# A change to a kernel

A Trainium2 kernel in Tile. Each change is traced through the code before it is run; then its result is given, and at the end why.

## The inputs

From the reference program:

~~~python
D_MODEL = 2048
BATCH = 1
SEQ = 256
DEPTH = 2
HEAD_DIM = 128
ROPE_THETA = 10000.0
BLOCK_Q = 128
EPS = 1e-6
NEG_INF = -1e30
A_HEADS = 8
A_KV_HEADS = 2
IDX_HEADS = 16
IDX_DIM = 128
IDX_TOPK = 256
CONV_CH = 1024
CONV_WIDTH = 31
C_HEADS = 8
N_BRANCH = 3
A_WIDTH = A_HEADS * HEAD_DIM
A_KV_WIDTH = A_KV_HEADS * HEAD_DIM
C_WIDTH = C_HEADS * HEAD_DIM
SPLITS = (A_WIDTH, A_KV_WIDTH, A_KV_WIDTH, A_WIDTH,
          IDX_HEADS * IDX_DIM, IDX_DIM, IDX_HEADS,
          2 * CONV_CH, CONV_CH,
          C_WIDTH, C_WIDTH, C_WIDTH, C_WIDTH,
          N_BRANCH * D_MODEL)
IN_WIDTH = sum(SPLITS)
kernel_name = "hybrid_dsa_conformer_stickbreak_block"
_drawn_inputs = setup_inputs
def setup_inputs(seed: int = 0) -> dict:
    key = jax.random.key(seed)
    ks = jax.random.split(key, 14)
    f32 = jnp.float32
    nrm = lambda k, shape, scale: jax.random.normal(k, shape, f32) * scale
    return {
        "x": nrm(ks[0], (BATCH, SEQ, D_MODEL), 1.0),
        "norm_w": 1.0 + nrm(ks[1], (DEPTH, D_MODEL), 0.02),
        "w_in": nrm(ks[2], (DEPTH, D_MODEL, IN_WIDTH), D_MODEL ** -0.5),
        "conv_w": nrm(ks[3], (DEPTH, CONV_WIDTH, 1, CONV_CH), CONV_WIDTH ** -0.5),
        "conv_b": nrm(ks[4], (DEPTH, CONV_CH), 0.01),
        "conv_ln_w": 1.0 + nrm(ks[5], (DEPTH, CONV_CH), 0.02),
        "conv_ln_b": nrm(ks[6], (DEPTH, CONV_CH), 0.01),
        "w_a_out": nrm(ks[7], (DEPTH, A_WIDTH, D_MODEL), A_WIDTH ** -0.5),
        "w_b_out": nrm(ks[8], (DEPTH, CONV_CH, D_MODEL), CONV_CH ** -0.5),
        "w_c_out": nrm(ks[9], (DEPTH, C_WIDTH, D_MODEL), C_WIDTH ** -0.5),
        "w_out": nrm(ks[10], (DEPTH, D_MODEL, D_MODEL), (2.0 * D_MODEL) ** -0.5),
        "final_norm_w": 1.0 + nrm(ks[11], (D_MODEL,), 0.02),
    }
def setup_inputs(seed=0):
    import zlib
    import numpy as np
    out = dict(_drawn_inputs(seed))
    spreads = {}
    factors = {'norm_w': 4.499, 'conv_b': 8.0, 'conv_ln_w': 8.0, 'conv_ln_b': 8.0, 'final_norm_w': 2.91}
    for name, (base, spread) in spreads.items():
        noise = np.random.default_rng([zlib.crc32(name.encode()), seed]).standard_normal(out[name].shape)
        drawn = base * np.exp(spread * noise) if base else spread * noise
        out[name] = __import__('jax').numpy.asarray(drawn.astype(out[name].dtype))
    for name, factor in factors.items():
        out[name] = (out[name] * factor).astype(out[name].dtype)
    return out
~~~

## The kernel

This version passes the check below. Parts that the changes do not touch are left out, as marked.

~~~python
from contextlib import ExitStack, contextmanager, nullcontext
from functools import partial
import concourse.bass as bass
import concourse.tile as tile
from concourse import mybir
from concourse._compat import with_exitstack
F32 = mybir.dt.float32
F32R = mybir.dt.float32r
AF = mybir.ActivationFunctionType
ALU = mybir.AluOpType
AX = mybir.AxisListType
P = 128
S = 256
NT = S // P
D = 2048
KD = D // P
CW = 1024
KC = CW // P
DEPTH = 2
NH = 8
NIH = 16
TOPK = 64
TAPS = 31
# ... lines 24 to 30 stand in the diff
EPS = 1e-6
NEG = -1e30
TAKEN = -3e38
# ... lines 34 to 38 left out
O_QC, O_KC, O_VC, O_ZC, O_G = 7824, 8848, 9872, 10896, 11920
P_CW, P_CB, P_LW, P_LB, P_END = 0, 248, 256, 264, 272
C_NW, C_ID, C_ONE, C_CB, C_SM, C_UP, C_COS, C_SIN, C_PR = (
# ... lines 42 to 44 left out
def trunk(ctx: ExitStack, tc: tile.TileContext, x, w_in, xt, w_a, w_b, w_c, w_out,
          fnw, consts, out):
    nc = tc.nc
    cp = ctx.enter_context(tc.tile_pool(name="consts", bufs=1))
    wp = ctx.enter_context(tc.tile_pool(name="weights", bufs=1))
    sp = ctx.enter_context(tc.tile_pool(name="slots", bufs=1))
    tp = ctx.enter_context(tc.tile_pool(name="temps", bufs=1))
    dp = ctx.enter_context(tc.tile_pool(name="scratch", bufs=1, space=bass.MemoryType.DRAM))
    ap = ctx.enter_context(tc.tile_pool(name="acc", bufs=2, space=bass.MemoryType.PSUM))
    mp = ctx.enter_context(tc.tile_pool(name="mm", bufs=2, space=bass.MemoryType.PSUM))
# ... lines 55 to 62 left out
    x0n = cp.tile([P, C_ID + S], F32, name="x0n")
    idle = tp.tile([P, P], F32, tag="dg", bufs=1, name="idle")
    nc.vector.memset(idle, 0.0)
    eps = cp.tile([P, 1], F32, name="eps")
    nc.vector.memset(eps, EPS)
# ... lines 68 to 73 stand in the diff
    smask2 = heads(cst[:, C_SM:C_SM + P], 2)
    cos1, sin1 = cst[:, C_COS:C_COS + S], cst[:, C_SIN:C_SIN + S]
    cos2, sin2 = heads(cos1, 2), heads(sin1, 2)
    uid = [0]
    def nm(s):
        uid[0] += 1
        return f"{s}_{uid[0]}"
    def slot(dt=F32):
        return sp.tile([P, KC, S], dt, tag="s8", bufs=13, name=nm("s8"))
    def big():
        return [slot(), slot()]
    def at(b, k):
        return b[k // KC][:, k % KC, :]
    def parts(n):
        return [slot(F32R).rearrange("p (k w) t -> p k w t", w=2) for _ in range(n // 4)]
    class Lazy(list):
        def __init__(self, n, make):
            super().__init__([None] * n)
            self.make = make
# ... lines 93 to 102 left out
    def split_at(b, k, n, src, ts=slice(0, S)):
        split(hi(b, k, n, ts), lo(b, k, n, ts), src)
    def mm_tile():
        return mp.tile([P, 1024], F32, tag="mm", name=nm("mm"))
    def acc_tile():
        return ap.tile([P, 512], F32, tag="acc", bufs=4, name=nm("acc"))
    def t4():
        return tp.tile([P, 1024], F32, tag="t4", bufs=4, name=nm("t4"))
    def ev():
        return tp.tile([P, 512], F32, tag="ev", bufs=3, name=nm("ev"))
    def small(w=16, bufs=8):
        return tp.tile([P, w], F32, tag=f"sm{w}", bufs=bufs, name=nm("sm"))
    waiting = []
# ... lines 116 to 122 left out
    pending = []
# ... lines 124 to 127 left out
    def step_on(e):
        with behind():
            try:
                e[0] = count[0] + next(e[1])
            except StopIteration:
                pending.remove(e)
# ... lines 134 to 150 left out
    def drain(after):
        if hold[0]:
            return
        while waiting and waiting[0][0] <= 0:
            with issue_after(after.ins):
                for f in waiting.pop(0)[1]:
                    f()
            break
        for it in waiting:
            it[0] -= 1
    def flush():
        with issue_after(newest_parts[1].ins):
            while waiting:
                for f in waiting.pop(0)[1]:
# ... lines 165 to 167 left out
    def load_unit(w, k0, kn, segs, dst=None):
        n = sum(c for _, c in segs)
        raw = wp.tile([P, kn, n], F32, tag="raw", bufs=RAWS, name=nm("raw"))
        if dst is None:
            dst = (wp.tile([P, kn, n], F32R, tag=t, bufs=3, name=nm(t)) for t in ("wh", "wl"))
        count[0] += 1
        with tc.high_priority():
            o = 0
            for c0, c in segs:
# ... lines 177 to 180 left out
                else:
                    with queued():
                        dma = nc.sync.dma_start(raw[:, :, o:o + c], src)
# ... lines 184 to 187 left out
                with queued():
                    first[0] = nc.sync.dma_start(cst, consts)
        return (raw, *dst)
# ... lines 191 to 200 stand in the diff
        low(u)
        return u[1:]
    def mult(o, lhsT, rhs, start, stop):
        newest[0] = nc.tensor.matmul(o, lhsT, rhs, start=start, stop=stop, skip_group_check=True)
        return newest[0]
    def chunk_T(w, c0, n, act, nk):
        nf = n // P
        acc = [acc_tile() for _ in range(nf)]
        ku = min(8, 1024 // n)
        for k0 in range(0, nk, ku):
# ... lines 211 to 216 left out
            for k in range(ku):
                for f in range(nf):
                    mm = mult(acc[f][:, :S], wl[:, k, f * P:(f + 1) * P], hi(act, k0 + k)[:, 0, :],
# ... lines 220 to 237 left out
    def turned(srcs, use, later=LATER, tmp=None):
        n = len(srcs)
        if tmp is None:
            tmp = tp.tile([P, n * 512], F32, tag="zt", bufs=1, name=nm("zt"))
        c = srcs[0].shape[1]
        z = away([v.rearrange("p (k e) -> p k e", e=P) for v in srcs], tmp[:, :n * c])
        def rest():
            y = tp.tile([P, n * 512], F32, tag="zy", bufs=1, name=nm("zy"))
            y = y[:, :n * c].rearrange("p (u k i) -> p u k i", u=n * 4, i=32)
            back(z, y)
            yield later - 2
            yield from use(y)
        pending.append([count[0] + 2, rest()])
# ... lines 251 to 254 left out
    def chunk_F(w, c0, act, nk, use, later=LATER):
# ... lines 256 to 267 left out
    def chunk_first(act, units, accs=None, ks=(0, KD)):
        acc = accs or token_accs()
        for k0 in range(*ks, 2):
# ... lines 271 to 274 left out
            for m, (n, (k, w_)) in enumerate(order):
                if between and m == (at or [len(ks)])[0]:
                    between()
                j, i = ((0, 0), (0, 1), (1, 0))[n]
                for t in range(NT):
                    mm = mult(acc[t], part(act, i, k, 1, slice(t * P, (t + 1) * P))[:, 0, :], w_[j],
# ... lines 281 to 292 stand in the diff
        return [acc_tile() for _ in range(NT)]
    def wide_accs():
        mm = mm_tile()
        return [mm[:, t * 512:(t + 1) * 512] for t in range(NT)]
    def chunk_N(w, segs, act, nk, ku=2, accs=None, ks=None):
        n = sum(c for _, c in segs)
        if accs is None:
            accs = token_accs()
        for k0 in range(*(ks or (0, nk)), ku):
            background(token_products(accs, n, unit(w, k0, ku, segs), act, k0, ku, nk, range(NT)))
        return accs
    def pieces(n):
        v = tp.tile([P, 512], F32R, tag="ev", bufs=3, name=nm("ev"))
        return v[:, :n], v[:, 256:256 + n]
    class Step:
        def __init__(self, load, mm, cost=1.0, late=False):
            self.load, self.mm, self.cost, self.late = load, mm, cost, late
            self.raw = self.parts = None
            self.events = []
        def at(self, offset, f, early=False):
            self.events.append((offset, early, f))
# ... lines 314 to 321 stand in the diff
        st = Step(lambda: raw_unit(w, k0, c0), None)
        def mm(w_):
            for i, j in ((0, 0), (1, 0), (0, 1)):
                for t, bank in enumerate(banks()):
                    for k in range(2):
                        a = part(act, i, k0 + k, 1, slice(t * P, (t + 1) * P))[:, 0, :]
                        m = mult(bank, a, w_[j][:, k, :], start and i + j + k == 0, stop and j == 1 and k == 1)
            return m
        st.mm = mm
        return st
    def once(make):
        kept = []
        def get():
            if not kept:
                kept.append(make())
            return kept[0]
        return get
    def chunk_steps(w, c0, act, nk, done, banks=None, ks=None, delay=1):
        banks = once(banks or token_accs)
        ks = ks or range(0, nk, 2)
        steps = [plain(w, k0, c0, act, banks, k0 == ks[0], k0 == ks[-1]) for k0 in ks]
# ... lines 343 to 349 stand in the diff
                if n not in banks:
                    banks[n] = acc_tile()
                return banks[n]
# ... lines 353 to 373 stand in the diff
            def product(name, a, k0, t, to, start, load, late=False):
                for h in range(2):
                    def mm(w_, h=h):
                        for i, j in ((0, 0), (1, 0), (0, 1)):
                            for k in range(2):
                                m = mult(bank(to), part(a, i, k0 + h * 2 + k, 1, slice(t * P, (t + 1) * P))[:, 0, :],
                                         w_[j][:, k, :], start and h + i + j + k == 0, False)
                        return m
                    self.steps[name, h] = Step(partial(load, h), mm, 0.5, late)
# ... lines 383 to 411 stand in the diff
        lists = {n: list(v) for n, v in named.items() if isinstance(v, list)}
        out = []
        for word in spec.split():
            n, _, many = word.partition("*")
            if n in lists:
                for _ in range(int(many or 1)):
                    out.append(lists[n].pop(0))
            else:
                g, p = n.split(".")
                out += [named[g][p, h] for h in range(2)] if len(p) == 2 else [named[g][p[:2], "ab".index(p[2])]]
        assert not any(lists.values()), {n: len(v) for n, v in lists.items()}
        return out
    def run(steps, extra=()):
        n = len(steps)
        events = {}
        for i, st in enumerate(steps):
            for off, early, f in st.events:
                events.setdefault((max(i + off, -PARTS), early), []).append(f)
# ... lines 430 to 448 stand in the diff
            mm = steps[s].mm(steps[s].parts[1:])
            for f in events.pop((s, False), ()):
                f()
            background(mm)
        for key in sorted(events):
            for f in events[key]:
                f()
        return [st.parts for st in steps[n:]]
    def rsqrt_mean(ssum, n, buf=None):
        w_ = ssum.shape[-1]
# ... lines 459 to 461 left out
        with tc.high_priority(offset=URGENT):
# ... lines 463 to 472 left out
    def diag_cols(r):
        h, l = pair(S)
        with tc.high_priority(offset=URGENT):
            for t in range(NT):
                ts, rt = slice(t * P, (t + 1) * P), r[:, t:t + 1]
# ... lines 478 to 484 left out
        return tuple(tp.tile([P, n], F32R, tag=t, bufs=1, name=nm(t)) for t in ("ph", "pl"))
# ... lines 486 to 496 left out
    def rope(acc, *dsts):
# ... lines 498 to 500 left out
        with tc.high_priority():
# ... lines 502 to 507 left out
            for dst in dsts:
                two = isinstance(dst, tuple)
# ... lines 510 to 528 left out
    def gate(c0, o, b, w, hx, done=None):
        for k in range(0, KC, 4):
            chunk_F(w, c0 + k * P, hx, KD, partial(gate_use, k, o, b, (lambda k=k: done.count(k // 4) < NT) if done is not None else None),
                    LATER + 2 if k else LATER - 1)
# ... lines 533 to 539 left out
    def x_squares(xc, ssq, q, ts, offset=URGENT):
        n = xc[0].shape[-1]
        sq = ev()
        with tc.high_priority(offset=offset):
            for xt, t in zip(xc, ts):
                nc.scalar.activation(sq[:, :n], xt, AF.Square, accum_out=ssq[:, t, q:q + 1])
    def x_parts_F(xn, k, nw, y):
# ... lines 547 to 553 left out
        with tc.high_priority(offset=URGENT):
            nc.vector.reduce_sum(s, ssq, axis=AX.X)
        return s
    x1 = dp.tile([NT, P, D], F32, name="x1")
    def next_x():
        return Lazy(KD // KC, slot), Lazy(KD // 4, lambda: parts(4)[0])
    xn = next_x()
    def load_x(k, n=2):
        with tc.high_priority(offset=URGENT), queued():
            first[0] = nc.sync.dma_start(xn[0][k // KC][:, k % KC:k % KC + n, :], xt[:, C_ID + k * S:C_ID + (k + n) * S].rearrange("p (k t) -> p k t", t=S))
    with tc.high_priority(offset=URGENT), queued():
        first[0] = nc.sync.dma_start(x0n, xt[:, :C_ID + S])
# ... lines 566 to 573 stand in the diff
        hx = parts(KD)
        xT, ux = xn
        rb = tp.tile([P, S], F32, tag="rb", bufs=1, name=nm("rb"))
        seg = [[(O_UG, 512)], [(O_UA, 512)]]
        with tc.manual_schedule(engines={nc.vector.engine}), ExitStack() as order:
            def scale_x(i):
                k = i * 2
                xs = xT[k // KC][:, k % KC:k % KC + 2, :]
                if layer:
# ... lines 583 to 633 left out
            def next_unit(k0):
                _, wh, wl = ready.pop(0)
# ... lines 636 to 683 left out
            def start_0(k0):
                if k0 == 0:
# ... lines 686 to 695 left out
                    raw, wh, wl = u = loaded.pop(0)
# ... lines 697 to 736 left out
            if layer == 0:
                ga, ua = both = token_accs(), token_accs()
# ... lines 739 to 742 left out
            else:
                order.close()
                ga, ua = both = token_accs(), token_accs()
# ... lines 746 to 789 left out
        def use_i(h, e, y, qi=qi, qi0=qi0, indexed=indexed):
# ... lines 791 to 797 left out
            nc.scalar.copy(s[64:128], e[0:64])
# ... lines 799 to 803 left out
            nc.vector.tensor_add(e[:, :, TOPK:], e[:, :, TOPK:], s[:, :, TOPK:])
            split(*(v[:, h:h + 4, :] for v in qi), e[:, :, TOPK:])
            indexed.append(h)
# ... lines 807 to 814 stand in the diff
            yield from rope_F(kiT, y)
            split(*ki, kiT)
        def key_index_values():
            a = chunk_N(w, [(O_KI, P + NIH), (O_VA, 256)], hx, KD)
            turned([v[:, :P] for v in a], use_ki, LATER - 3)
            for t in range(NT):
                with tc.high_priority():
                    split(va[0][:, t, :], va[1][:, t, :], a[t][:, P + NIH:P + NIH + 256])
# ... lines 823 to 829 left out
        for h in range(0, NIH, 4):
            if h == NIH - 4:
                key_index_values()
            acc = token_accs()
            low_ = mm_tile().rearrange("p (f t) -> p f t", f=4)[:, :, :S - TOPK]
            for k0 in range(0, KD, 2):
                wh, wl = unit(w, k0, 2, [(O_QI + h * P, 512)])
                for k in range(2):
                    kk = k0 + k
                    for i in range(2):
                        mult(acc[0], part(hx, i, kk, 1, slice(P, S))[:, 0, :], wh[:, k, :], kk + i == 0,
                             kk == KD - 1 and i == 1)
                    mult(acc[1], hq[:, kk, :], wh[:, k, :], kk == 0, kk == KD - 1)
                for k in range(2):
                    kk = k0 + k
                    for f in range(4):
                        mm = mult(low_[:, f, :], wl[:, k, f * P:(f + 1) * P], hi(hx, kk)[:, 0, TOPK:],
                                  kk == 0 and f % 2 == 0, kk == KD - 1)
                background(mm)
            e = t4()[:, :4 * (S - TOPK)].rearrange("p (k t) -> p k t", k=4)
# ... lines 850 to 856 stand in the diff
        bias = {}
        def choose(sc, bs, cb, rows):
            for _ in range(TOPK // 8):
                m8 = small(8)[rows, :]
                nc.vector.max(m8, sc)
                nc.vector.match_replace(sc, m8, sc, TAKEN)
            nc.vector.tensor_scalar(bs, sc, -2e38, NEG, op0=ALU.is_gt, op1=ALU.mult)
            nc.vector.tensor_tensor(bs, bs, cb, op=ALU.min)
        def index_first(qi0=qi0, kiT=kiT, wi2=wi2, bias=bias, indexed=indexed):
# ... lines 866 to 873 stand in the diff
                                 start=True, stop=True)
            rl = t4()
            nc.scalar.activation(rl, ps, AF.Relu)
            for i in range(NIH // 2):
                r_ = rl[:, i * P:(i + 1) * P]
                if i == 0:
                    nc.vector.tensor_scalar(sc, r_, wi2[:, :1], None, op0=ALU.mult)
                else:
                    nc.vector.scalar_tensor_tensor(sc, r_, wi2[:, i:i + 1], sc, op0=ALU.mult, op1=ALU.add)
            yield 4
            up = slice(TOPK, P)
            nc.scalar.copy(bs[up, :P], sc[:TOPK, :])
            nc.vector.tensor_add(sc[up, :], sc[up, :], bs[up, :P])
            nc.vector.tensor_add(sc[up, :], sc[up, :], cb[up, :])
            choose(sc[up, :], bs[up, :P], cb[up, :], up)
            nc.vector.tensor_copy(bs[:TOPK, :P], cb[:TOPK, :])
            bias[0] = bs
        def index(qi=qi, ki=ki, wi=wi, bias=bias, indexed=indexed):
# ... lines 892 to 899 stand in the diff
                    hd = g * 4 + q
                    for n, (i, j) in enumerate(((0, 0), (0, 1), (1, 0))):
                        nc.tensor.matmul(ps[:, q * S:(q + 1) * S], qi[i][:, hd, :], ki[j][:, 0, :],
                                         start=n == 0, stop=n == 2)
                rl = t4()
                nc.scalar.activation(rl, ps, AF.Relu)
                for q in range(4):
                    hd = g * 4 + q
                    nc.vector.scalar_tensor_tensor(sc, rl[:, q * S:(q + 1) * S], wi[:, hd:hd + 1],
# ... lines 909 to 922 left out
        qcT = slot()
        def use_q(h, y, qcT=qcT):
# ... lines 925 to 929 left out
        def attend(t, cs, qaT=qaT, roped=roped, kaT=kaT, qk=qk, va=va, bias=bias, attended=attended):
# ... lines 931 to 933 left out
            while True:
                wait = roped.get(cs[-1] * 4, count[0]) + (3 if t else 12) - count[0]
# ... lines 936 to 959 left out
            mx, sm = small(nh), small(nh)
# ... lines 961 to 972 left out
            ph, pl = pair(1024)
# ... lines 974 to 997 left out
        ga = parts(KC)
# ... lines 999 to 1001 left out
        for j in range(2):
            a = chunk_N(w, [(O_VC + j * 512, 512)], hx, KD)
            for t in range(NT):
                with tc.high_priority():
                    nc.scalar.copy(vcr[:, t, j * 512:(j + 1) * 512], a[t])
        finish()
        settle()
        def diag(b):
            return (b[:, :512].rearrange("p (h t) -> p h t", h=2)[:, :, 0:P],
# ... lines 1011 to 1018 stand in the diff
                split(*kp, kcT[:, h0:h0 + 4, 0:P])
            yield 2
            pss = [mm_tile() for _ in range(2)]
            for h in range(4):
                for n, (i, j) in enumerate(((0, 0), (0, 1), (1, 0))):
                    nc.tensor.matmul(pss[h // 2][:, h % 2 * S:(h % 2 + 1) * S], kp[i][:, h, :], qp[j][:, h, :],
# ... lines 1025 to 1029 left out
            for ps in pss:
                nk, lb = t4(), t4()
# ... lines 1032 to 1046 left out
            for nk, lb in pairs:
# ... lines 1048 to 1058 left out
                    nc.tensor.matmul(pc[:, 512:768], upper_r, v[:, 512:768], start=i == 0, stop=i == 1)
                nc.vector.tensor_sub(lb[:, :768], lb[:, :768], pc[:, :768])
                nc.scalar.activation(lb[:, :768], lb[:, :768], AF.Exp)
# ... lines 1062 to 1069 stand in the diff
                for g, (_, lb) in enumerate(pairs):
                    split(*(v[:, g * 512:(g + 1) * 512] for v in wp_), lb[:, :512])
            yield 3
            po = mm_tile()
            for q in range(4):
                for n, (i, j) in enumerate(((0, 0), (0, 1), (1, 0))):
                    nc.tensor.matmul(po[:, q * S:(q + 1) * S], vp[i][:, q * P:(q + 1) * P],
# ... lines 1077 to 1097 left out
        def conv_norm(cv=cv, pr=pr):
            yT = sp.tile([P, KC, S + PAD], F32, tag="yT", bufs=1, name=nm("yT")).rearrange("p k t -> p (k t)")
            red = [yT[:, i * S:(i + 1) * S] for i in range(4)]
            sums = red[2:]
            for i in range(2):
                nc.vector.tensor_reduce(red[i], cv[:, i * 4:i * 4 + 4, :].rearrange("p c t -> p t c"), op=ALU.add, axis=AX.X)
# ... lines 1104 to 1110 stand in the diff
            for i in range(2):
                cs = cv[:, i * 4:i * 4 + 4, :]
                nc.vector.tensor_sub(cs, cs, heads(ps[:, :S], 4))
                sq = t4()
                nc.scalar.activation(sq.rearrange("p (c t) -> p c t", c=4), cs, AF.Square)
                yield 1
                nc.vector.tensor_reduce(sums[i], sq.rearrange("p (c t) -> p t c", c=4), op=ALU.add, axis=AX.X)
# ... lines 1118 to 1124 stand in the diff
            r = rsqrt_mean(ps[:, :S], 1, yT[:, 4 * S:8 * S])
            yield 1
            for i in range(2):
# ... lines 1128 to 1130 left out
                sg = t4()
# ... lines 1132 to 1140 left out
        def mg(j, t, mgs=mgs):
            return mgs[j // 2][:, j % 2, t, :]
        mx = Lazy(KD // 4, lambda: parts(4)[0])
        mf = Lazy(1, slot)
        def use_m(j, y, mx=mx, mf=mf):
# ... lines 1146 to 1149 left out
        def gated(g, sg):
            for t in range(NT):
                nc.scalar.activation(sg[t], g[t], AF.Sigmoid)
        def merge(b, j, y, sg):
            for t in range(NT):
                dst = mg(j, t)
                if b == 0:
                    nc.vector.tensor_mul(dst, y[t], sg[t])
# ... lines 1158 to 1167 stand in the diff
                gated(g, sg)
            if j == 0:
                settle()
# ... lines 1171 to 1176 stand in the diff
            ssq = small(8).rearrange("p (t j) -> p t j", t=NT)
            xfr = Lazy(NT, lambda: slot().rearrange("p a b -> p (a b)"))
            fwl = Lazy(1, lambda: slot().rearrange("p a b -> p (a b)"))
        else:
            ssq = small(8).rearrange("p (t j) -> p t j", t=NT)
            xn = next_x()
        nwn = cst[:, C_NW + (DEPTH - 1) * KD:C_NW + DEPTH * KD]
        def residual(c0, n):
            xc = t4()[:, :NT * n].rearrange("p (t d) -> p t d", t=NT)
# ... lines 1186 to 1190 left out
        def emit_x(xc, accs, q, c0, ts):
            n = xc.shape[-1]
            with tc.high_priority(offset=URGENT):
                for a_, t in zip(accs, ts):
                    nc.vector.tensor_add(xc[:, t, :], a_, xc[:, t, :])
            if last:
                sq = ev()
                for t in ts:
                    with tc.high_priority(offset=URGENT):
                        nc.scalar.activation(sq[:, :n], xc[:, t, :], AF.Square, accum_out=ssq[:, t, q:q + 1])
# ... lines 1201 to 1208 stand in the diff
                nc.scalar.dma_start(x1[:, :, c0:c0 + n].rearrange("t p d -> p t d"), xc)
        def differences(x8, sums, ks):
            h = len(ks)
            (a11, a12), (a21, a22) = ([x8[i][:, :, t * P:(t + 1) * P] for i in range(2)] for t in range(NT))
# ... lines 1213 to 1218 left out
        sums = parts(KC)
        for ks in ((0, 1), (2, 3)):
            x8 = t4().rearrange("p (k t) -> p k t", t=S)
            for i in range(2):
                nc.vector.tensor_add(x8[:, i * 2:i * 2 + 2, :], hi(hx, i * 4 + ks[0], 2).bitcast(F32), lo(hx, i * 4 + ks[0], 2).bitcast(F32))
            differences([x8[:, i * 2:i * 2 + 2, :] for i in range(2)], sums, ks)
        gb = Lazy(KC // 4, lambda: parts(4)[0])
        wc, wb, wo = w_c[layer], w_b[layer], w_out[layer]
        held = {}
        def keep_gate(b, j, g):
            sg = held[b, j] = t4().rearrange("p (t d) -> p t d", t=NT)
            gated(g, [sg[:, t, :] for t in range(NT)])
        def merged(b, j, y):
# ... lines 1232 to 1239 stand in the diff
            def finished():
                xc = kept_x.pop(q)
                emit_x(xc, banks(), q, q * 512, list(range(NT)))
                store_x(xc, q * 512)
            def ask():
                kept_x[q] = residual(q * 512, 512)
            banks = once(banks or wide_accs)
# ... lines 1247 to 1253 stand in the diff
                     for k0 in range(KC, KD, 2)] for i in range(2)]
            for i in range(2):
                rest[i][-1].at(1, lambda i=i: keep_gate(b, j + i, [g.bank(v) for v in ("XY", "ZW")[i]]))
            return g, rest[0], rest[1]
        def products(b, wy, j, gx):
            return chunk_steps(wy, j * 512, gx, KC, partial(merged, b, j), wide_accs)
        def gate_steps(c0, o, b, done):
            out = []
            for k in range(0, KC, 4):
                def use(y, k=k):
                    return gate_use(k, o, b, done, y)
                out += chunk_steps(w, c0 + k * P, hx, KD, lambda a, use=use, k=k: turned(a, use, LATER + 2 if k else LATER - 1))
            return out
        def norm():
            flush()
            start(conv_norm())
        p0 = 0 if last else 2
        osums = Lazy(2, lambda: parts(4)[0])
        def output_sums():
# ... lines 1273 to 1285 stand in the diff
        o = Seven(wo, p0 * 512, mx, osums)
        qs = {}
        for q in range(4):
# ... lines 1289 to 1310 stand in the diff
            extra = [plain(w_in[layer + 1], k0, O_UG, None, None, False, False) for k0 in range(0, 2 * PRE, 2)]
        order = ExitStack()
        pass
        pass
        early_parts = run(steps, extra)
# ... lines 1316 to 1320 left out
        with tc.high_priority(offset=URGENT):
            nc.vector.reduce_sum(known, ssq[:, :, :3], axis=AX.X)
            nc.vector.tensor_scalar(half, known, -0.5 / D, -0.5 * EPS, op0=ALU.mult, op1=ALU.add)
# ... lines 1324 to 1330 stand in the diff
            unit(w_out[layer], KC + k0, 2, [(c0, n)], dst=(oh[k0 // 4][:, ks, :], ol[k0 // 4][:, ks, :]))
        for t in range(NT):
            m, r, b = (small(1) for _ in range(3))
            kn, hf, ss = known[:, t:t + 1], half[:, t:t + 1], ssq[:, t, 3:4]
            if t < NT - 1:
                for h in range(2):
# ... lines 1337 to 1344 stand in the diff
                sq = ev()
                for j, (pt, s_) in enumerate(((acc_tile(), sa), (acc_tile(), ss))):
                    js = slice(j * 256, (j + 1) * 256)
                    for q, (i, v) in enumerate(((0, oh), (1, oh), (0, ol))):
                        for k in range(2):
                            mult(pt[:, :256], part(mx, i, KD - 2 + k, 1, slice(t * P, (t + 1) * P))[:, 0, :],
                                 v[1][:, 2 + k, js], q == 0 and k == 0, q == 2 and k == 1)
                    with tc.high_priority(offset=URGENT):
# ... lines 1353 to 1418 left out
~~~

## The check

Each version is built for the chip and then run in the instruction-level simulator with its race detector on. The run must end, and the outputs must be finite and agree with the reference within bounds. A version can fail by a data race, a semaphore race, a deadlock, NaN or inf, wrong values, a read of memory that it has not written, or a refusal by the build. The simulator fills memory that was never written with NaN and refuses most reads of bytes that still belong to an earlier tile. Tile gives a tile its slot at its first write; tiles of one tag take their slots in the order in which the code first writes them, while other ready work may be reordered; a deadlock over slots is found when the kernel is built.

## Change 1, to the kernel above

~~~diff
--- before.py
+++ after.py
@@ -24,7 +24,7 @@
 PRE = 2
 RAWS = 5
 PARTS = 2
-LOADS = 4
+LOADS = 5
 LATER = 10
 URGENT = 10 ** 6
 PAD = TAPS - 1
@@ -68,6 +68,10 @@
     ident = cst[:, C_ID:C_ID + P]
     upper = cst[:, C_UP:C_UP + P]
     ones = cst[:, C_ONE:C_ONE + P]
+    ar = cp.tile([P, 2048], F32, name="ar")
+    ar_ka = ar[:, :512].rearrange("p (c t) -> p c t", t=S)
+    ar_ki = ar[:, 512:768].rearrange("p (c t) -> p c t", t=S)
+    ar_sc, ar_bs = ([ar[:, o + i * S:o + (i + 1) * S] for i in range(2)] for o in (768, 1280))
     upper_r, ones_r = (cp.tile([P, P], F32R, name=n) for n in ("upper_r", "ones_r"))
     def heads(a, n):
         return a.unsqueeze(1).to_broadcast([a.shape[0], n, a.shape[-1]])
@@ -191,10 +195,11 @@
     def high(u):
         with tc.high_priority():
             newest_parts[0] = nc.scalar.copy(u[1], u[0])
-    def low(u):
+    def low(u, more=True):
         with tc.high_priority():
             newest_parts[1] = sub = nc.vector.tensor_sub(u[2], u[0], u[1].bitcast(F32))
-        drain(sub)
+        if more:
+            drain(sub)
     def unit(*args, **kw):
         u = load_unit(*args, **kw)
         high(u)
@@ -281,12 +286,12 @@
                               k == 0 and n == 0, k == KD - 1 and n == 2)
             background(mm)
         return acc
-    def token_products(accs, n, w_, act, k0, ku, nk, ts):
+    def token_products(accs, n, w_, act, k0, ku, nk, ts, first_k=0):
         for i, j in ((0, 0), (1, 0), (0, 1)):
             for t, acc in zip(ts, accs):
                 for k in range(ku):
                     a = part(act, i, k0 + k, 1, slice(t * P, (t + 1) * P))[:, 0, :]
-                    mm = mult(acc[:, :n], a, w_[j][:, k, :], k0 + k == 0 and i == 0 and j == 0,
+                    mm = mult(acc[:, :n], a, w_[j][:, k, :], k0 + k == first_k and i == 0 and j == 0,
                               k0 + k == nk - 1 and j == 1)
         return mm
     def token_accs():
@@ -314,8 +319,16 @@
             return self
     def source(w, k0, kn, c0, n=512):
         return w[k0 * P:(k0 + kn) * P, c0:c0 + n].rearrange("(k p) c -> p k c", p=P)
+    def va_pair():
+        v = sp.tile([P, 2, NT, 2 * P], F32R, tag="va", bufs=1, name=nm("va"))
+        return [v[:, i] for i in range(2)]
+    ring = [0]
     def raw_unit(w, k0, c0):
-        raw = wp.tile([P, 2, 512], F32, tag="raw", bufs=RAWS, name=nm("raw"))
+        ring[0] += 1
+        if ring[0] % (RAWS + 1):
+            raw = wp.tile([P, 2, 512], F32, tag="raw", bufs=RAWS, name=nm("raw"))
+        else:
+            raw = sp.tile([P, 2, 512], F32, tag="va", bufs=1, name=nm("va"))
         nc.sync.dma_start(raw, source(w, k0, 2, c0))
         return raw
     def plain(w, k0, c0, act, banks, start, stop, nk=2):
@@ -343,7 +356,7 @@
         steps[-1].at(delay, lambda: done(banks()))
         return steps
     class Seven:
-        def __init__(self, w, c0, act, sums, added=()):
+        def __init__(self, w, c0, act, sums, added=("P1", "P4")):
             self.banks = banks = {}
             self.steps = {}
             def bank(n):
@@ -353,21 +366,17 @@
             self.bank = bank
             def block(k, n, h):
                 return source(w, k * 4 + h * 2, 2, c0 + n * 512)
-            twos = {}
+            homes = [ar[:, h * 1024:(h + 1) * 1024].rearrange("p (k c) -> p k c", k=2) for h in range(2)]
+            third = {}
             def two(h):
-                g = "pl" if h else "ph"
-                twos[h] = tp.tile([P, 1024], F32, tag=g, bufs=1, name=nm(g)).rearrange("p (k c) -> p k c", k=2)
-                nc.sync.dma_start(twos[h], block(0, 1, h))
+                nc.sync.dma_start(homes[h], block(0, 1, h))
             def more(h, k, n):
-                nc.gpsimd.dma_start(twos[h], block(k, n, h), accum_op=ALU.add)
-            fourth = {}
-            def four(h):
-                fourth[h] = raw_unit(w, 4 + h * 2, c0 + 512)
-            def plus(h):
-                nc.vector.tensor_add(twos[h], twos[h], fourth[h])
-            third = {}
+                nc.gpsimd.dma_start(homes[h], block(k, n, h), accum_op=ALU.add)
+            def plus(h, name):
+                nc.vector.tensor_add(homes[h], homes[h], self.steps[name, h].raw)
             def three(h):
-                third[h] = wp.tile([P, 2, 512], F32, tag="raw", bufs=RAWS, name=nm("raw"))
+                g = ("ph", "pl")[h]
+                third[h] = tp.tile([P, 1024], F32, tag=g, bufs=1, name=nm(g)).rearrange("p (k c) -> p k c", k=2)
                 nc.sync.dma_start(third[h], block(0, 1, h))
             def and_more(h):
                 nc.gpsimd.dma_start(third[h], block(1, 1, h), accum_op=ALU.add)
@@ -383,29 +392,37 @@
             def unit_of(k, n):
                 return lambda h: raw_unit(w, k * 4 + h * 2, c0 + n * 512)
             product("M1", act, 0, 0, "X", True, unit_of(0, 0))
-            product("M5", sums, 4, 1, "W", True, lambda h: twos[h], True)
-            product("M6", sums, 0, 0, "Y", False, lambda h: twos[h], True)
+            product("M5", sums, 4, 1, "W", True, lambda h: homes[h], True)
+            product("M6", sums, 0, 0, "Y", False, lambda h: homes[h], True)
             product("M2", act, 4, 0, "X", False, unit_of(1, 0))
             product("M7", sums, 0, 1, "Y", False, lambda h: third[h], True)
             product("M3", sums, 4, 0, "Z", False, unit_of(1, 1))
-            product("M4", act, 4, 1, "Y", False, lambda h: twos[h], True)
+            product("M4", act, 4, 1, "Y", False, lambda h: homes[h], True)
+            st = self.steps
             for h in range(2):
-                st = self.steps
-                st["M5", h].at(-PARTS - 8, partial(two, h), True)
-                st["M5", h].at(-PARTS - 5, partial(more, h, 0, 0), True)
-                if "M6" in added:
-                    st["M6", h].at(-PARTS - 5, partial(four, h), True)
-                    st["M6", h].at(-PARTS, partial(plus, h), True)
+                st["M5", h].at(-PARTS - 9, partial(two, h), True)
+                if "P1" in added:
+                    st["M1", h].at(-PARTS + 1, partial(plus, h, "M1"), True)
                 else:
-                    st["M5", h].at(-PARTS + 1, partial(more, h, 1, 1), True)
-                st["M6", h].at(-PARTS + 1, partial(more, h, 1, 0), True)
-                st["M7", h].at(-PARTS - 7, partial(three, h), True)
+                    st["M5", h].at(-PARTS - 5, partial(more, h, 0, 0), True)
+                st["M5", h].at(-PARTS + 1, partial(more, h, 1, 1), True)
+                if "P4" in added:
+                    st["M2", h].at(-PARTS + 1, partial(plus, h, "M2"), True)
+                else:
+                    st["M6", h].at(-PARTS + 1, partial(more, h, 1, 0), True)
+                st["M7", h].at(-PARTS - 8, partial(three, h), True)
                 st["M7", h].at(-PARTS - 4, partial(and_more, h), True)
-            st["M1", 1].at(1, lambda: nc.scalar.copy(bank("Y"), bank("X")))
             held = once(ev)
-            st["M5", 1].at(1, lambda: nc.scalar.copy(held(), bank("W")))
-            st["M6", 1].at(1, lambda: nc.vector.tensor_sub(bank("Z"), held(), bank("Y")))
-            st["M7", 1].at(1, lambda: nc.vector.tensor_sub(bank("W"), held(), bank("Y")))
+            def copied(n, get):
+                with tc.high_priority(offset=URGENT):
+                    nc.scalar.copy(get(), bank(n))
+            st["M1", 1].at(0, partial(copied, "X", lambda: bank("Y")))
+            st["M5", 1].at(0, partial(copied, "W", held))
+            def fork(n):
+                with tc.high_priority(offset=URGENT):
+                    nc.vector.tensor_sub(bank(n), held(), bank("Y"))
+            st["M6", 1].at(0, partial(fork, "Z"))
+            st["M7", 1].at(0, partial(fork, "W"))
         def __getitem__(self, key):
             return self.steps[key]
     def gather(spec, **named):
@@ -430,19 +447,19 @@
         steps = [*steps, *extra]
         got = 0
         for s in range(-PARTS, n):
-            for f in events.pop((s, True), ()):
-                f()
             while got < len(steps) and got <= s + PARTS + LOADS:
                 if not steps[got].late:
                     steps[got].raw = steps[got].load()
                 got += 1
+            for f in events.pop((s, True), ()):
+                f()
             if s + PARTS < len(steps):
                 st = steps[s + PARTS]
                 if st.raw is None:
                     st.raw = st.load()
                 st.parts = (st.raw, *(wp.tile([P, 2, 512], F32R, tag=t, bufs=3, name=nm(t)) for t in ("wh", "wl")))
                 high(st.parts)
-                low(st.parts)
+                low(st.parts, st.cost == 1)
             if s < 0:
                 continue
             count[0] += steps[s].cost
@@ -566,8 +583,6 @@
     load_x(1, 1)
     ssq = None
     for layer in range(DEPTH):
-        while len(pending) > 1:
-            step_on(pending[0])
         w = w_in[layer]
         nw = (cst if layer else x0n)[:, C_NW + layer * KD:C_NW + (layer + 1) * KD]
         pr = cst[:, C_PR + layer * P_END:C_PR + (layer + 1) * P_END]
@@ -807,8 +822,8 @@
         hq = slot(F32R).rearrange("p a (b t) -> p (a b) t", t=P)
         for v in range(KD // 4):
             nc.scalar.copy(hq[:, v * 4:v * 4 + 4, :].rearrange("p k (w t) -> p k w t", w=2), hx[v][:, :, :, TOPK:P])
-        kiT = sp.tile([P, 1, S], F32, tag="kiT", bufs=1, name=nm("kiT"))
-        va = [sp.tile([P, NT, 2 * P], F32R, tag=v, bufs=1, name=nm(v)) for v in ("vah", "val")]
+        kiT = ar_ki
+        va = va_pair()
         wi = small(NIH, 2)
         wi2 = tp.tile([P, NIH // 2], F32, tag="wi2", bufs=1, name=nm("wi2"))
         def use_ki(y, ki=ki, kiT=kiT):
@@ -850,7 +865,7 @@
             with tc.high_priority():
                 nc.scalar.copy(e, low_)
             turned(acc, partial(use_i, h, e), LATER + 1 if h < NIH - 4 else LATER - 2)
-        kaT = sp.tile([P, 2, S], F32, tag="kaT", bufs=1, name=nm("kaT"))
+        kaT = ar_ka
         rope(chunk_T(w, O_KA, 256, hx, KD), kaT)
         qk = slot(F32R)
         split(qk[:, 0:2, :], qk[:, 2:4, :], kaT)
@@ -866,8 +881,7 @@
             while len(indexed) < NIH // 4:
                 yield 1
             cb = cst[:, C_CB + P:C_CB + S]
-            sc = tp.tile([P, S], F32, tag="sc", bufs=2, name=nm("sc"))[:, :P]
-            bs = tp.tile([P, S], F32, tag="bias", bufs=2, name=nm("bias"))
+            sc, bs = ar_sc[0][:, :P], ar_bs[0]
             ps = mm_tile()
             for i in range(NIH // 2):
                 nc.tensor.matmul(ps[:, i * P:(i + 1) * P], qi0[:, i * P:(i + 1) * P], kiT[:, 0, :P],
@@ -892,8 +906,7 @@
             while len(indexed) < NIH // 4:
                 yield 1
             cb = cst[:, C_CB:C_CB + S]
-            sc = tp.tile([P, S], F32, tag="sc", bufs=2, name=nm("sc"))
-            bs = tp.tile([P, S], F32, tag="bias", bufs=2, name=nm("bias"))
+            sc, bs = ar_sc[1], ar_bs[1]
             for g in range(NIH // 4):
                 ps = mm_tile()
                 for q in range(4):
@@ -1011,8 +1024,7 @@
                     b[:, 512:768].rearrange("p (h t) -> p h t", h=2))
         stuck = []
         def stick(h0, stuck=stuck, qcT=qcT, kcT=kcT, vcr=vcr, diag=diag):
-            kp = [sp.tile([P, NT, 2 * P], F32R, tag=v, bufs=1, name=nm(v)).rearrange("p a (b t) -> p (a b) t", t=P)
-                  for v in ("vah", "val")]
+            kp = [v.rearrange("p a (b t) -> p (a b) t", t=P) for v in va_pair()]
             qp = [v.rearrange("p (h t) -> p h t", h=4) for v in pair(1024)]
             with behind():
                 split(*qp, qcT[:, h0:h0 + 4, :])
@@ -1062,8 +1074,7 @@
                 for d in diag(lb):
                     nc.vector.tensor_mul(d, d, smask2)
             yield 2
-            vp = [sp.tile([P, NT, 2 * P], F32R, tag=v, bufs=1, name=nm(v)).rearrange("p a b -> p (a b)")
-                  for v in ("vah", "val")]
+            vp = [v.rearrange("p a b -> p (a b)") for v in va_pair()]
             wp_ = pair(1024)
             with behind():
                 split(*vp, vcr[:, 0, h0 * P:(h0 + 4) * P])
@@ -1104,7 +1115,7 @@
                 yield 1
             nc.vector.tensor_add(red[0], red[0], red[1])
             vs = mean_parts(red[0])
-            yield 3
+            yield 8
             ps = mm_tile()
             summed_parts(ps[:, :S], vs)
             yield 1
@@ -1118,7 +1129,7 @@
                 yield 1
             nc.vector.tensor_add(sums[0], sums[0], sums[1])
             vs = mean_parts(sums[0])
-            yield 4
+            yield 8
             ps = mm_tile()
             summed_parts(ps[:, :S], vs)
             yield 1
@@ -1158,10 +1169,7 @@
                 else:
                     nc.vector.tensor_mul(sg[t], y[t], sg[t])
                     nc.vector.tensor_add(dst, dst, sg[t])
-        for j in range(4):
-            if j == 2:
-                gc = parts(KC)
-                gate(O_ZC, qcT, gc, w, hx, stuck)
+        for j in range(2):
             g = chunk_N(w, [(O_G + j * 512, 512)], hx, KD)
             sg = [ev() for _ in range(NT)]
             with tc.high_priority():
@@ -1171,6 +1179,8 @@
             y = chunk_N(w_a[layer], [(j * 512, 512)], ga, KC)
             with tc.high_priority():
                 merge(0, j, y, sg)
+        gc = parts(KC)
+        gate(O_ZC, qcT, gc, w, hx, stuck)
         last = layer == DEPTH - 1
         warm_sqrt()
         if last:
@@ -1201,8 +1211,8 @@
                     nc.vector.tensor_mul(xfr[t][:, c0:c0 + n], xc[:, t, :], fwl[0][:, c0:c0 + n])
             else:
                 x_squares([xc[:, t, :] for t in ts], ssq, q, ts)
-                turned([xc[:, t, :] for t in ts], partial(x_parts_F, xn, c0 // P, nwn), LATER - 2 + (q == 3),
-                       t4() if q == 1 else None)
+                turned([xc[:, t, :] for t in ts], partial(x_parts_F, xn, c0 // P, nwn), LATER - (2, 2, 3, 4)[q],
+                       t4() if q % 2 else None)
         def store_x(xc, c0):
             if not last:
                 n = xc.shape[-1]
@@ -1232,8 +1242,8 @@
             sg = held.pop((b, j))
             merge(b, j, y, [sg[:, t, :] for t in range(NT)])
             if b == 1:
-                turned([mg(j, t) for t in range(NT)], partial(use_m, j), LATER - 3)
-        kept_x, acc3 = {}, once(lambda: [mm_tile()[:, :512] for _ in range(NT)])
+                turned([mg(j, t) for t in range(NT)], partial(use_m, j), LATER - 3 * (j == 3))
+        kept_x, acc3 = {}, once(wide_accs)
         def output(q, banks, k0):
             if last and q == 3:
                 return [plain(wo, k, q * 512, mx, acc3, k == 0, False) for k in range(0, KC, 2)]
@@ -1247,7 +1257,7 @@
             steps = [plain(wo, k, q * 512, mx, banks, k == 0, k == KD - 2) for k in range(k0, KD, 2)]
             steps[-1].at(1, finished).at(-4, ask)
             return steps
-        def gates(b, j, added=()):
+        def gates(b, j, added=("P1", "P4")):
             c0 = O_G + b * D + j * 512
             g = Seven(w, c0, hx, sums, added)
             rest = [[plain(w, k0, c0 + i * 512, hx, lambda i=i: [g.bank(v) for v in ("XY", "ZW")[i]], False, k0 == KD - 2)
@@ -1273,13 +1283,13 @@
             x8 = mf[0]
             for ks in ((0, 1), (2, 3)):
                 differences([x8[:, i * 4 + ks[0]:i * 4 + ks[0] + 2, :] for i in range(2)], osums, ks)
-        g2, c2, d2 = gates(2, 0, ("M6",))
+        g2, c2, d2 = gates(2, 0)
         h2, e2, f2 = gates(2, 2)
         g1, c1, d1 = gates(1, 0)
         h1, e1, f1 = gates(1, 2)
         y2, y1 = ([products(b, wy, j, gx) for j in range(4)] for b, wy, gx in ((2, wc, gc), (1, wb, gb)))
         zb = gate_steps(O_ZB, cv, gb, lambda: bool(stages))
-        zb[0].at(-24, norm)
+        zb[0].at(-16, norm)
         y1[3][0].at(0, output_sums)
         if last:
             y1[3][1].at(0, lambda: nc.sync.dma_start(fwl[0], fnw.partition_broadcast(P)))
@@ -1289,22 +1299,24 @@
             own = q in (p0, p0 + 1)
             banks = (lambda v: lambda: [o.bank(n) for n in v])("ZW" if q - p0 else "XY") if own else None
             qs[q] = output(q, banks, KC if own else 0)
-        rest = "g.M7 g.M3a g.M3b d g.M4a d g.M4b d*2 c*4"
-        woven = "g.M1a y g.M1b y g.M5a y g.M5b y g.M6a y g.M6b y g.M2a y g.M2b y " + rest
-        steps = gather("g.M1 g.M5 g.M6 g.M2 " + rest, g=g2, c=c2, d=d2)
-        steps += gather(woven, g=h2, y=y2[0] + y2[1], c=e2, d=f2)
+        begin = "g.M1a y g.M5a y g.M1b y g.M5b y g.M6a y g.M6b y g.M2a y g.M2b y g.M7a g.M7b "
+        rest = "g.M3a g.M3b d g.M4a d g.M4b c d c d c*2"
+        steps = chunk_steps(w, O_G + 2 * 512, hx, KD, partial(keep_gate, 0, 2)) + products(0, w_a[layer], 2, ga)
+        steps += gather(begin + rest, y=chunk_steps(w, O_G + 3 * 512, hx, KD, partial(keep_gate, 0, 3), wide_accs), g=g2, c=c2, d=d2)
+        steps += products(0, w_a[layer], 3, ga)
+        steps += gather(begin + rest, g=h2, y=y2[0] + y2[1], c=e2, d=f2)
         steps += zb
-        steps += gather(woven, g=g1, y=y2[2] + y2[3], c=c1, d=d1)
-        steps += gather(woven, g=h1, y=y1[0] + y1[1], c=e1, d=f1)
+        steps += gather(begin + rest, g=g1, y=y2[2] + y2[3], c=c1, d=d1)
+        steps += gather(begin + rest, g=h1, y=y1[0] + y1[1], c=e1, d=f1)
         steps += y1[2] + y1[3]
         c, d = 2 - p0, 3 - p0
         if last:
-            steps += qs[c][:6] + gather(
-                "g.M1 g.M5 g.M2 c*2 g.M6 d*4 g.M7 g.M3a g.M3b f g.M4a f g.M4b f*2 e*4",
-                g=o, c=qs[c][6:], d=qs[d], e=qs[p0], f=qs[p0 + 1])
+            steps += qs[c][:4] + qs[d] + gather(
+                "g.M1a c g.M5a g.M1b c g.M5b g.M6a c g.M6b c g.M2a g.M2b g.M7 g.M3a g.M3b f g.M4a f g.M4b f*2 e*4",
+                g=o, c=qs[c][4:], e=qs[p0], f=qs[p0 + 1])
         else:
             steps += qs[c][:4] + qs[d][:4] + gather(
-                "g.M1a c g.M1b c g.M5a d g.M5b d g.M6a c g.M6b c g.M2a d g.M2b d g.M7 g.M3a g.M3b f g.M4a f g.M4b f*2 e*4",
+                "g.M1a c g.M5a c g.M1b d g.M5b d g.M6a c g.M6b c g.M2a d g.M2b d g.M7 g.M3a g.M3b e g.M4a e g.M4b e*2 f*4",
                 g=o, c=qs[c][4:], d=qs[d][4:], e=qs[p0], f=qs[p0 + 1])
         extra = []
         if not last:
@@ -1324,7 +1336,10 @@
             nc.vector.tensor_scalar(known, known, 1.0 / D, EPS, op0=ALU.mult, op1=ALU.add)
         c0, n = 1536, 512
         xc = residual(c0, n)
-        accs = acc3()
+        head = acc3()
+        accs = [head[0], acc_tile()]
+        with tc.high_priority():
+            nc.vector.tensor_add(xc[:, 1, :], head[1], xc[:, 1, :])
         oh, ol = ([slot(F32R).rearrange("p (k a) t -> p k (a t)", a=2) for _ in range(2)] for _ in range(2))
         for k0 in range(0, KC, 2):
             ks = slice(k0 % 4, k0 % 4 + 2)
@@ -1337,8 +1352,8 @@
                     token_products([accs[t]], n, (oh[h], ol[h]), mx, KC + h * 4, 4, KD, [t])
                 emit_x(xc, [accs[t]], 3, c0, [t])
             else:
-                token_products([accs[t]], n, (oh[0], ol[0]), mx, KC, 4, KD, [t])
-                token_products([accs[t]], n, (oh[1], ol[1]), mx, KC + 4, 2, KD - 2, [t])
+                token_products([accs[t]], n, (oh[0], ol[0]), mx, KC, 4, KD, [t], KC)
+                token_products([accs[t]], n, (oh[1], ol[1]), mx, KC + 4, 2, KD - 2, [t], KC)
                 with tc.high_priority(offset=URGENT):
                     nc.vector.tensor_add(xc[:, t, :], accs[t], xc[:, t, :])
                 sa, kn, hf = (small(1) for _ in range(3))
~~~

### Trace

1. Hunks in order.
- `LOADS` goes 4 to 5. A constant tile `ar` [P, 2048] F32 carries views `ar_ka` (0:512), `ar_ki` (512:768), `ar_sc` (768:1280) and `ar_bs` (1280:1792).
- `low` may skip `drain`. `token_products` gains `first_k`.
- Tag `va` (bufs 1) replaces `vah`/`val`. `raw_unit` sends each sixth raw to `va`.
- `Seven`: sums live in `homes` (halves of `ar`), `third` moves to `ph`/`pl`, `plus` adds the raws of M1 and M2, and bank copies move to offset 0.
- `run`: loads come before early events. The pending loop at the layer start goes.
- `kiT`, `kaT`, `sc`, `bs` move into `ar`, and `kp`/`vp` into `va`. The waits in `conv_norm` grow.
- Branch 0, j = 2, 3 moves into `steps`. Offsets of `turned` change, `acc3` becomes a wide tile, and the specs are rewritten.
- In the tail, `accs[1]` becomes a fresh bank and `head[1]` goes into `xc`.

2. Space. `ar` adds 8192 B. Gone are `kiT` 1024, `kaT` 2048, `sc` 2x1024 and `bias` 2x1024, together 7168. `vah`+`val` are 4096, and `va` is 2·2·256·4 = 4096. A raw in it is 2·512·4 = 4096, the same size. Net growth is 1024 B. The total cannot be formed from the printed lines.

3. Are the overlapping `ar` views safe? They are slices of one tile, so Tile orders a write after earlier reads of it. The code order must be right: `kiT`, `kaT`, `sc` and `bs` serve index and attend. `two` first fires inside `run`, after the `settle()` at j == 0 and after `ga` has been consumed by two products, which needs the attention output. The next layer writes `ar_ki` after the last `homes` read. There is no clobber.

4. Seven with spec `begin`. Positions: M1a 0, y 1, M5a 2, y 3, M1b 4, y 5, M5b 6, y 7, M6a 8, M6b 10, M2a 12, M2b 14, y 15, M7a 16, M7b 17, M3a 18, M3b 19, d 20, M4a 21, d 22, M4b 23. Parts of unit u are made in trip u-2, after that trip's early events.
- h=0: `two` at 2-11 = -9. `plus` M1 at 0-1 = -1. M5a parts at 0 read B01+B00. `more(1,1)` at 1, M6a parts at 6. `plus` M2 at 11, M4a parts at 19.
- h=1: `two` at -5, `plus` M1b at 3, M5b parts at 4, `more` at 5, M6b parts at 8, `plus` M2b at 13, M4b parts at 21.

The contents match the old sequence: 01+00, then +11, then +10.

5. Does the next Seven overwrite `homes` early? Between g1 and h1 there are six units after M4b at p, so M5a is at p+9 and `two(0)` fires at p-2. M4a's parts were made at p-4, so half 0 is free. `two(1)` fires at p+2, and M4b's parts were made at p-2. This is closed by `st["M5", h].at(-PARTS - 9, ...)` with those positions.

6. `last` spec: M1a 0, M5a 2, M1b 3, M5b 5, M6a 6, M6b 8, M2a 10, M2b 11, M7 12 and 13. `plus` M1b at 2, before M5b parts at 3. `more` h=0 at 1, M6a parts at 4. `more` h=1 at 4, M6b parts at 6. `plus` M2a at 9, after M6b's parts. The order holds.

7. List counts, since `gather` asserts emptiness. `begin` has 8 y, against 8 chunk steps or two products of 4. `rest` has 4 c and 4 d, each from range(8,16,2). Last: c is 4 of 8, `qs[3]` is 4, f 1+1+2, e 4. Layer 0: c after M1a, M5a, M6a, M6b; d after M1b, M5b, M2a, M2b; e 1+1+2; f 4. All are empty.

8. Raw ring. Trip s loads unit s+7 while parts take s+2, so six are live; 5 raw plus 1 `va` cover that. `plus` reads unit s+1 in trip s after the load of s+7 is written in the code. Could that read find a new tile? A slot is released only after every accessor, and Vector's `plus` needs only its own raw's load and the accesses to `homes` written earlier in the code (for M2 also the reads by M6's parts), so the load waits and likely no cycle closes. `self.steps[name, h].raw` is set by then.

9. `va` against sticks. If `vp` is first written while a raw in `va` is unread, the slot frees after that raw's `high`/`low`. These run at high priority and depend only on earlier steps' wh/wl. Conversely a raw behind `kp` waits for stick matmuls that do not use that raw. Ready work may pass, so no loop is visible.

10. Banks. X opens at M1a, W at M5a. Y is copied from X at M1b offset 0, before M6. `fork("Z")` comes after M6b and before M7a, and `fork("W")` after M7b. c and d extend XY after M4 and ZW after M3. Y and Z are accumulated onto engine-written data, which by the Trainium skill's PSUM page adds only where the written bit is set. Banks of tag `acc` are last written 512 wide by the full-width chunks, with start on the first matmul, so the bits are set in all columns. PSUM is 4 + 2·2 = 8 banks.

11. Slots of tag `s8`, 13. At the start of `steps`: hx 4, mgs up to 2, ga 2, cv 1, sums 2, gc 2 = 13, with qcT, kcT and vcr live until the sticks and the gate end. Does `ga`, now living through `products(0, ..., 3, ga)`, close a cycle? `gc[1]` may wait for `ga`, but the products over `ga` need no `gc`; `y2` needs `gc` only afterwards. A late mgs[1] may wait for kcT, vcr or qcT, freed by stick and gate. The stick has at least about 44 counts before `merged(0, 2)`. The allocation lines are partly left out, so this is the tightest place.

12. t4: (0,3), (2,0) and (2,1) can be held together, three of four; (0,3) is released by its own product. b == 0 merges of j = 2 and 3 precede the other branches' merges for those j, since `y2[2]` comes much later. `mg` is written before it is added to.

13. `ph`/`pl`: in h2 `third` is loaded at 6 and 7 and its parts made at 14 and 15. `norm` fires near 14 of a 30-unit gather, and the `conv_norm` pair comes from `pieces`, tag `ev`, not from `ph`/`pl`. The order is consistent, and `third` is independent of that pair.

14. Tail. `head[0]` continues with `first_k=0`, never true for k0 = KC, so it accumulates. `accs[1]` starts at KC with `first_k` = KC; the second call, from KC+4, never restarts. `head[1]` is added to `xc` once, then `accs[1]`. The sum is complete.

15. Removed pending loop. In layer 0 q=2 finishes near n-4, and its use falls a few counts past the end of `run`. Are `xT` and `ux` read before that write is emitted? Layer 1 starts with k from q=0, and each unit steps the pending work; q=3 was already allowed to stay pending, and its delay falls from LATER-1 to LATER-4. The deciding lines 583 to 745 are left out.

16. Weighing. No printed line gives a fault. The riskiest new access is `plus` on `homes` against the M6 and M4 parts, closed by the event positions of steps 4 to 6. Residual risk is a slot cycle among `s8`, `va`, t4 and mm, and next the pending work at the layer border. The forecast is a pass.

Verdict before the run: it passes the check (chance of passing: 75 in 100).

### Result

The version passed the check. It also gave the right result on a Trainium2 chip.

## Why change 1 passed

A near version deadlocked:

~~~text
DeadlockException: Deadlock detected!
Tile mm_2959_16311 (needed by I-16314, InstMatmult from kernel.py::209) is waiting for a slot of tag 'mm' of pool 'mm' (bufs=2); all of that tag's slots are held by mm_2942_16221, mm_2958_16310.
Tile va_2996_16503 (needed by I-16504, InstDMACopy from kernel.py::332) is waiting for a slot of tag 'va' of pool 'slots' (bufs=1); all of that tag's slots are held by va_2962_16341.
Tile wh_2963_16343 (needed by I-16345, InstTensorCopy from kernel.py::197) is waiting for a slot of tag 'wh' of pool 'weights' (bufs=3); all of that tag's slots are held by wh_2948_16265, wh_2951_16283, wh_2960_16325.
[cut]
~~~

From that version to this one (the hunks that bear on the fault; 3 others are left out):

~~~diff
--- before.py
+++ after.py
@@ -1243,6 +1243,6 @@
             merge(b, j, y, [sg[:, t, :] for t in range(NT)])
             if b == 1:
-                turned([mg(j, t) for t in range(NT)], partial(use_m, j), LATER - 3)
-        kept_x, acc3 = {}, once(lambda: [mm_tile()[:, :512] for _ in range(NT)])
+                turned([mg(j, t) for t in range(NT)], partial(use_m, j), LATER - 3 * (j == 3))
+        kept_x, acc3 = {}, once(wide_accs)
         def output(q, banks, k0):
             if last and q == 3:
@@ -1312,7 +1312,7 @@
         c, d = 2 - p0, 3 - p0
         if last:
-            steps += qs[c][:4] + qs[d][:2] + gather(
-                "g.M1a d g.M5a d g.M1b c g.M5b c g.M6a c g.M6b c g.M2 g.M7 g.M3a g.M3b f g.M4a f g.M4b f*2 e*4",
-                g=o, c=qs[c][4:], d=qs[d][2:], e=qs[p0], f=qs[p0 + 1])
+            steps += qs[c][:4] + qs[d] + gather(
+                "g.M1a c g.M5a g.M1b c g.M5b g.M6a c g.M6b c g.M2a g.M2b g.M7 g.M3a g.M3b f g.M4a f g.M4b f*2 e*4",
+                g=o, c=qs[c][4:], e=qs[p0], f=qs[p0 + 1])
         else:
             steps += qs[c][:4] + qs[d][:4] + gather(
~~~

The easiest place to break is the `mm` tag: two slots. In the last layer `qs[c]` (output 2) takes one through `once(banks or wide_accs)` and, after `qs[c][:4]`, holds it until its last four units, woven into the gather, are done. The diff starts `qs[d]` (output 3, whose banks are `acc3`) in between. `acc3 = once(wide_accs)` puts both of its banks in one `mm` tile, so two tiles are live for two slots.

The near version kept `[mm_tile()[:, :512] for _ in range(NT)]`, which is two tiles, and also started `qs[d]` after `qs[c][:4]`. That needs three. Its message fits: a matmul in `mult` wants `mm_2959` while `mm_2942` and `mm_2958` hold both slots. Likely `mm_2942` is output 2's tile and the consecutive 2958 and 2959 are the pair of `acc3`. Output 2 can release its tile only after its later matmuls, whose parts need `wh` slots, and all three of those are likely held by units of `qs[d]` that wait for `mm_2959`. The `wh` wait listed is likely the link that closes the cycle, and the `va` wait likely a consequence.

The rule is the message's `bufs=2` plus the code's tile counts. In the kernel before the change, the same two-tile `acc3` was protected by order: `qs[c][:6]`, then `c*2` before the first `d`.

The trace in hindsight. The forecast was right, but no step counted the tiles that decide it. Step 1 noted that `acc3` "becomes a wide tile", step 10 summed PSUM as "4 + 2·2 = 8 banks", and step 16 left mm as residual risk. None asked how many `mm` tiles are live when `qs[d]` starts inside `qs[c]`. The positions in steps 4 to 6, the list counts and the 1024 B growth recount correctly. Steps 11, 13 and 15 rested partly on left-out lines, and the "about 44 counts" of step 11 cannot be recounted from what is printed. The result settles the slot doubts on `s8`, `va`, t4 and mm, and the layer border, for this version; the chip run gave the right result too.

To carry over. When a reordered step list starts one output before another has finished, count the live tiles of each PSUM tag against its bufs, by tile calls and not by banks used.
